# A change to a kernel

A Trainium2 kernel in raw Bass. Each change is traced through the code before it is run; then its result is given, and at the end why.

## The inputs

From the reference program:

~~~python
D_MODEL = 1024
BATCH = 1
SEQ = 1024
DEPTH = 1
DEC_BATCH = 8
DEC_SEQ = 1
PAST_LEN = 8192
PAGE_SIZE = 128
GLA_HEADS = 4
GLA_DK = 64
GLA_DV = 128
GLA_LOWRANK = 16
GLA_TAU = 16.0
GLA_CHUNK = 64
GLA_QK = GLA_HEADS * GLA_DK
GLA_V = GLA_HEADS * GLA_DV
ML_HEADS = 4
ML_D = 128
ML_CHUNK = 64
ML_W = ML_HEADS * ML_D
S5_GROUP = 16
S5_GROUPS = 32
S5_P = 64
S5_WIDTH = S5_GROUP * S5_GROUPS
MEM_LEN = 256
X_HEADS = 4
X_DH = D_MODEL // X_HEADS
D_FF = 2816
CONV_W = 3
EPS = 1e-6
NEG_BIG = -1e30
IN_SPLIT_SIZES = (GLA_QK, GLA_QK, GLA_V, GLA_V, GLA_LOWRANK,
                  ML_W, ML_W, ML_W, ML_W, ML_HEADS, ML_HEADS,
                  S5_WIDTH, D_MODEL, D_MODEL, D_MODEL)
W_IN_COLS = sum(IN_SPLIT_SIZES)
kernel_name = 'hybrid_gla_mlstm_s5_decoder_step'
~~~

The reference program's inputs, by name, type and shape:

~~~text
x_prompt: float32 [1, 1024, 1024]
x_sample: float32 [8, 1, 1024]
mem_prompt: float32 [1, 256, 1024]
cache_mem_k: float32 [1, 8, 256, 4, 256]
cache_mem_v: float32 [1, 8, 256, 4, 256]
state_gla: float32 [1, 8, 4, 64, 128]
state_mlstm_c: float32 [1, 8, 4, 128, 128]
state_mlstm_n: float32 [1, 8, 4, 128]
state_mlstm_m: float32 [1, 8, 4]
state_s5_re: float32 [1, 8, 32, 64]
state_s5_im: float32 [1, 8, 32, 64]
state_ffn_conv: float32 [1, 8, 2, 5632]
norm_mix: float32 [1, 1024]
w_in: float32 [1, 1024, 7192]
w_gla_alpha: float32 [1, 16, 256]
b_gla_alpha: float32 [1, 256]
gla_head_norm: float32 [1, 512]
b_mlstm_i: float32 [1, 4]
b_mlstm_f: float32 [1, 4]
mlstm_head_norm: float32 [1, 512]
s5_lam_re: float32 [1, 32, 64]
s5_lam_im: float32 [1, 32, 64]
s5_log_dt: float32 [1, 32]
s5_b_re: float32 [1, 32, 64, 16]
s5_b_im: float32 [1, 32, 64, 16]
s5_c_re: float32 [1, 32, 16, 64]
s5_c_im: float32 [1, 32, 16, 64]
s5_d: float32 [1, 512]
s5_w_glu: float32 [1, 512, 512]
w_branch_a: float32 [1, 512, 1024]
w_branch_b: float32 [1, 512, 1024]
w_branch_c: float32 [1, 512, 1024]
w_out: float32 [1, 1024, 1024]
norm_cross: float32 [1, 1024]
norm_mem: float32 [1, 1024]
w_cq: float32 [1, 1024, 1024]
w_ck: float32 [1, 1024, 1024]
w_cv: float32 [1, 1024, 1024]
w_co: float32 [1, 1024, 1024]
norm_ffn: float32 [1, 1024]
w_ffn_up: float32 [1, 1024, 5632]
ffn_conv_w: float32 [1, 3, 5632]
ffn_conv_b: float32 [1, 5632]
w_ffn_down: float32 [1, 2816, 1024]
norm_final: float32 [1024]
~~~

## The kernel

This version passes the check below. Parts that the changes do not touch are left out, as marked.

~~~python
import concourse.bass as bass
from concourse import mybir
from contextlib import ExitStack
import math
import numpy as np
F32 = mybir.dt.float32
F32R = mybir.dt.float32r
U8 = mybir.dt.uint8
ACT = mybir.ActivationFunctionType
ALU = mybir.AluOpType
AX = mybir.AxisListType
D = 1024
T = 1024
B = 8
N = T + B
TG, NTG = 344, 3
KT = D // 128
# ... lines 18 to 20 left out
MEM = 256
# ... lines 22 to 42 left out
G_OUT = G_GATE + 24
G_CQ, G_CO = G_OUT + 8, G_OUT + 16
# ... lines 45 to 51 left out
O_WPL = O_WL + 8192
O_TMP = O_WPL + N * 4
O_RB = O_TMP + 2 * N * 4
O_GT = O_RB + N * 4
O_ROWS = O_GT + N * 4
# ... lines 57 to 69 left out
FILLED = len(FILL_SLAB)
# ... lines 71 to 87 left out
def program(nc, I, O):
    ctx = ExitStack()
    with ctx:
# ... lines 91 to 95 left out
        ps = ctx.enter_context(nc.psum_tensor("ps", [128, 8, 512], F32))
# ... lines 97 to 113 left out
        CF = cst("CF", [128, 5, 128])
        IDENT, MASKNEG, ONES, PSW = (CF[:, k, :] for k in (0, 2, 3, 4))
# ... lines 116 to 130 left out
        def two(k):
            return ps[:, k:k + 2, :].rearrange("p a (c i) -> p (a c) i", i=128)
# ... lines 133 to 136 left out
        acc_ready, acc_free = sem("acc_ready"), [sem("acc_free0"), sem("acc_free1")]
# ... lines 138 to 145 left out
        def sp_weights(sp):
# ... lines 147 to 158 left out
            with sp.Fori(0, (N_SLABS - first) // 2) as i:
                for s in range(2):
                    sp.wait_ge(w_lo, i * 2 + s + first - 1)
                    src = I["wslabs"][bass.ds(i * 2 + s + first, 1)].rearrange("a p k m -> (a p) k m")
# ... lines 163 to 251 left out
        def pe_first(pe, n0, g0, ks, xl=None):
# ... lines 253 to 298 left out
        def act_norm(act, k, ks, width, hi=None):
# ... lines 300 to 405 left out
        def pe_mem(pe):
# ... lines 407 to 409 left out
            def keys(n, s):
                pe.wait_ge(w_lo, n + 1)
                split_product(pe, [ps[:, 3 * s, 0:MEM]], s, lambda k, t: MEMH[:, k, :],
                              lambda k, t: MEML[:, k, :], 0, KT).then_inc(acc_ready, 1)
# ... lines 414 to 836 left out
        def pool_glu(pool):
            for m in range(2, 4):
                pool.wait_ge(acc_ready, GR_GLU + m - 1)
                pool.dma_start(WPL[:, m % 2], I["wplain"][m]).then_inc(wp_loaded[m % 2], 16)
        def pool_store_yc(pool):
            pool.wait_ge(glu_out, 4)
            pool.dma_start(I["yc"], YC[:]).then_inc(yc_stored, 16)
            pool.dma_start(MQT, I["spill"][0:4].rearrange("h p n -> p h n")).then_inc(mq_in, 16)
# ... lines 845 to 848 left out
        def act_headnorm_root(act, k):
            act.wait_ge(hn_sum, k + 1)
            nc.scalar.activation(RB[:, 0:4 * B], ps[:, 6, 0:4 * B], ACT.Sqrt, bias=EPSC, scale=1.0 / 128).then_inc(hn_rms, 1)
        def pe_headnorm(pe, k):
            pe.wait_ge(hn_sq, k + 1)
            pe.matmul(ps[:, 6, 0:4 * B], ONES, TMP[:, 0, 0:4 * B], start=True, stop=True).then_inc(hn_sum, 1)
# ... lines 855 to 877 left out
        BCOL = nxt("BCOL", [128, NCH, 4])
# ... lines 879 to 902 left out
        def pool_mlstm(pool):
            for h in range(4):
# ... lines 905 to 907 left out
                pool.dma_start(CS[:, :, :], I["c0"][h]).then_inc(ml_cs_in, 16)
# ... lines 909 to 914 left out
            pool.dma_start(GVT[:, :, :], I["spill"][12:16].rearrange("h p n -> p h n")).then_inc(gl_in, 16)
            pool.dma_start(GQT[:, :, :], I["spill"][8:10].rearrange("h p n -> p h n")).then_inc(gl_in, 16)
            pool.dma_start(GKT[:, :, :], I["spill"][10:12].rearrange("h p n -> p h n")).then_inc(gl_in, 16)
            pool.dma_start(O["n_s"], NS[:, :, :]).then_inc(ml_out, 16)
            pool.dma_start(O["m"], MOUT[:, :]).then_inc(ml_out, 16)
        def act_mlstm(act, st):
            act.wait_ge(ml_x, 1)
            st.link(nc.scalar.activation(R[3][:, :], R[3][:, :], ACT.Exp, scale=-1.0))
            nc.scalar.activation(R[3][:, :], R[3][:, :], ACT.Ln, bias=1.0).then_inc(ml_l1, 1)
# ... lines 924 to 926 left out
            nc.scalar.activation(ROWS[64:68, 0:T], R[2][:, 0:T], ACT.Exp).then_inc(ml_rows, 1)
            nc.scalar.activation(R[4][:, 0:T], R[4][:, 0:T], ACT.Exp, scale=-1.0).then_inc(ml_rows, 1)
            nc.scalar.activation(R[5][:, 0:T], R[5][:, 0:T], ACT.Exp).then_inc(ml_rows, 1)
            nc.scalar.activation(ROWS[64:68, T:N], R8[1][:, :], ACT.Exp).then_inc(ml_rows, 1)
            nc.scalar.activation(ROWS[0:4, T:N], R8[3][:, :], ACT.Exp).then_inc(ml_rows, 1)
            nc.scalar.activation(ROWS[32:36, T:N], R8[4][:, :], ACT.Exp).then_inc(ml_rows, 1)
            nc.scalar.activation(ROWS[96:100, T:N], R8[2][:, :], ACT.Exp, scale=-1.0).then_inc(ml_rows, 1)
            act_project(act, SL_MV + 2, G_MV + 2, 2, MK, 6)
            for h in range(4):
# ... lines 936 to 940 left out
                nc.scalar.activation(V1[:, :, 0:128], two(3), ACT.Copy).then_inc(ml_v, 1)
                act_fill(act, f"m{h}a")
                act.wait_ge(ml_pe, ml_at("ds", h + 1))
                for c in range(NCH):
                    nc.scalar.activation(TMP[:, 0, chunk(c)], two(3)[:, c, :], ACT.Exp,
                                         bias=BCOL[:, c, h:h + 1]).then_inc(ml_exp, 1)
                act.wait_ge(ml_pe, ml_at("eb", h + 1))
                nc.scalar.activation(EB[:, :, :].rearrange("p a b -> p (a b)"), ps[:, 7, 0:32],
                                     ACT.Copy).then_inc(ml_ebo, 1)
# ... lines 950 to 952 left out
                nc.scalar.activation(KST[:, :], ps[0:8, 7, 128:256], ACT.Copy).then_inc(ml_kst, 1)
# ... lines 954 to 958 left out
                nc.scalar.activation(DEN[:, 2, :], DEN[:, 1, :], ACT.Sqrt, bias=EPSC, scale=1.0 / 128).then_inc(ml_rt, 1)
# ... lines 960 to 974 left out
        def dve_mlstm(dve, st):
# ... lines 976 to 1015 left out
            for h in range(4):
# ... lines 1017 to 1021 left out
                nc.vector.tensor_tensor(ST[:, :, :], c8(TMP[:, 0, 0:T]), two(5), M).then_inc(ml_dve, 1)
# ... lines 1023 to 1025 left out
                nc.vector.tensor_tensor(QA[:, :, :], c8(MQT[:, h, 0:T]), two(3), M).then_inc(ml_dve, 1)
# ... lines 1027 to 1053 left out
                nc.vector.tensor_tensor(VD[:, :, :], ps[0:8, 7, 256:384].unsqueeze(1).to_broadcast([8, 8, 128]),
                                        IDENT[0:8, 0:8].unsqueeze(2).to_broadcast([8, 8, 128]), M).then_inc(ml_dve, 1)
                dve_fill(dve, f"m{h}d")
                dve.wait_ge(ml_sq, h + 1)
                nc.vector.tensor_reduce(DEN[:, 1, :], c8(TMP[:, 0, 0:T]), AX.X, AD).then_inc(ml_dve, 1)
# ... lines 1059 to 1065 left out
                nc.vector.tensor_tensor(CS[:, :, :], CS[:, :, :], two(3), AD).then_inc(ml_dve, 1)
# ... lines 1067 to 1073 left out
        def pe_mlstm(pe):
# ... lines 1075 to 1085 left out
            for h in range(4):
# ... lines 1087 to 1125 left out
                pe.wait_ge(ml_dve, ml_did("ks", h + 1))
                pe.transpose(ps[0:8, 7, 128:256], KS[:, :], IDENT)
                pe.transpose(ps[0:8, 7, 256:384], MVT[:, h, T:N], IDENT).then_inc(ml_pe, 1)
# ... lines 1129 to 1145 left out
        def gated(m0_g, sl, base_m, func, tiles):
# ... lines 1147 to 1153 left out
            def dve_part(dve, m):
                dve.wait_ge(ml_gate, base_m + m + 1)
                dve.sem_inc(acc_free[(m0_g + m) % 2], 1)
                nc.vector.tensor_tensor(tiles[:, m, :], tiles[:, m, :], TMP[:, m % 2, :], ALU.mult).then_inc(ml_y, 1)
# ... lines 1158 to 1160 left out
        def pool_store_yb(pool):
            pool.wait_ge(ml_y, 4)
            pool.dma_start(I["yb"], MQT).then_inc(yb_stored, 16)
# ... lines 1164 to 1192 left out
        def pool_gla(pool):
            pool.wait_ge(ml_out, 160)
            pool.wait_ge(hn_done, 4)
            for hp in range(2):
# ... lines 1197 to 1199 left out
                pool.dma_start(GS[:, :, :], I["gs0"][hp]).then_inc(gl_gs, 16)
# ... lines 1201 to 1206 left out
            pool.dma_start(RAWC[:], I["yc"]).then_inc(yc_in, 16)
        def act_gla_decay(act, st):
            act.wait_ge(ml_dve, ml_did("qn", 4))
            for hp in range(2):
                act.wait_ge(gl_a, hp + 1)
                nc.scalar.activation(t3(AX_[:, hp, :]), acc(hp), ACT.Identity, bias=BALPHA[:, hp:hp + 1]).then_inc(gl_x, 1)
            act_headnorm_square(act, MQT)
            act_headnorm_root(act, 0)
            for hp in range(2):
                act.wait_ge(gl_abs, hp + 1)
                st.link(nc.scalar.activation(LX[:, hp, :], LX[:, hp, :], ACT.Exp, scale=-1.0))
                nc.scalar.activation(LX[:, hp, :], LX[:, hp, :], ACT.Ln, bias=1.0).then_inc(gl_ln, 1)
            for m in range(4):
                mo_act(act, m)
        def act_gla(act, st):
            def start(hp):
                act.wait_ge(gl_kdx, hp + 1)
                nc.scalar.activation(QT[:, :], QT[:, :], ACT.Exp).then_inc(gl_kde, 1)
                ends = GB[:, hp, 0:T].rearrange("p (c i) -> p c i", i=128)[:, :, 127]
                nc.scalar.activation(EG[:, 0:8], ends, ACT.Exp).then_inc(gl_eg, 1)
                nc.scalar.activation(EG[:, 8:16], GB[:, hp, T:N], ACT.Exp).then_inc(gl_eg, 1)
            start(0)
            for hp in range(2):
# ... lines 1230 to 1232 left out
                nc.scalar.activation(VTOK[:, :, :], four(3), ACT.Copy).then_inc(gl_v, 1)
                act_fill(act, f"g{hp}a")
                act.wait_ge(gl_tr, 2 * hp + 2)
                nc.scalar.activation(KD[:, :, :], two(3), ACT.Copy).then_inc(gl_kdt, 1)
# ... lines 1237 to 1239 left out
                for l in range(1, LEVELS):
# ... lines 1241 to 1243 left out
                    nc.scalar.activation(q_[:, :, 1, :], q_[:, :, 1, :], ACT.Exp).then_inc(gl_e, 1)
                    nc.scalar.activation(k_[:, :, 0, :], k_[:, :, 0, :], ACT.Exp).then_inc(gl_e, 1)
                    act_fill(act, f"g{hp}{l - 1}")
                act.wait_ge(gl_p, LEVELS * hp + LEVELS)
                nc.scalar.activation(QT[:, :], GB[:, hp, 0:T], ACT.Exp).then_inc(gl_qe, 1)
# ... lines 1249 to 1252 left out
                nc.scalar.activation(GMS[:, :], GMS[:, :], ACT.Sqrt, bias=EPSC, scale=1.0 / 128).then_inc(gl_rt, 1)
                act_fill(act, f"g{hp}o")
                act.wait_ge(gl_ot, hp + 1)
                for h2 in range(2):
                    nc.scalar.activation(GVT[:, 2 * hp + h2, 0:T].rearrange("p (c i) -> p c i", i=128),
                                         two(3 + 2 * h2), ACT.Copy, scale=GLAN[:, 2 * hp + h2:2 * hp + h2 + 1]).then_inc(gl_oo, 1)
                act.wait_ge(gl_os, hp + 1)
                nc.scalar.activation(GVT[:, 2 * hp:2 * hp + 2, T:N], ps[:, 7, 384:400].rearrange("p (b h) -> p h b", h=2),
                                     ACT.Copy).then_inc(gl_oso, 1)
# ... lines 1262 to 1289 left out
        def dve_gla(dve, st):
# ... lines 1291 to 1311 left out
            for hp in range(2):
# ... lines 1313 to 1324 left out
                for h2 in range(2):
                    if h2 or hp:
                        dve.wait_ge(gl_kv, 2 * hp + h2)
                    nc.vector.tensor_tensor(GVD[:, :, :],
                                            ps[0:8, 7, 128 + 128 * h2:256 + 128 * h2].unsqueeze(1).to_broadcast([8, 8, 128]),
                                            IDENT[0:8, 0:8].unsqueeze(2).to_broadcast([8, 8, 128]), M).then_inc(gl_vd, 1)
# ... lines 1331 to 1334 left out
                nc.vector.tensor_tensor(GS[:, :, :], GS[:, :, :], two(5), AD).then_inc(gl_sn, 1)
# ... lines 1336 to 1377 left out
                nc.vector.tensor_reduce(GMS[:, :], ATT[:, :, :], AX.X, AD).then_inc(gl_ms, 1)
# ... lines 1379 to 1397 left out
        def pe_gla(pe):
            pe.wait_ge(acc_free[1], (G_MO + 4) // 2)
            pe.wait_ge(gl_in, 48)
            for hp in range(2):
# ... lines 1402 to 1404 left out
                for h2 in range(2):
                    for c in range(NCH):
                        last = pe.transpose(two(3 + 2 * h2)[:, c, :], GVT[:, 2 * hp + h2, chunk(c)], IDENT)
                last.then_inc(gl_tr, 1)
                pe.transpose(ps[0:8, 7, 0:128], GKT[:, hp, T:N], IDENT)
                for h2 in range(2):
                    last = pe.transpose(ps[0:8, 7, 128 + 128 * h2:256 + 128 * h2], GVT[:, 2 * hp + h2, T:N], IDENT)
                last.then_inc(gl_kt8, 1)
                if hp == 0:
                    pe.wait_ge(acc_free[0], (G_MO + 5) // 2)
# ... lines 1415 to 1417 left out
                for c in range(NCH):
                    last = pe.transpose(two(3)[:, c, :], QT[:, chunk(c)], IDENT)
# ... lines 1420 to 1438 left out
                for l in range(LEVELS):
# ... lines 1440 to 1445 left out
                    for c in range(NCH):
                        for h2 in range(2):
                            pr = slice(64 * h2, 64 * h2 + 64)
                            last = pe.matmul(two(3 + 2 * h2)[:, c, :], k_[pr, chunk(c)], q_[pr, chunk(c)],
# ... lines 1450 to 1454 left out
                for h2 in range(2):
                    for c in range(NCH):
                        pe.matmul(two(3 + 2 * h2)[:, c, :], ATT[:, h2 * 8 + c, :], VTOK[:, h2 * 8 + c, :],
                                  start=True, stop=False)
                        last = pe.matmul(two(3 + 2 * h2)[:, c, :], QT[:, chunk(c)], SZ[:, c, h2, :], start=False, stop=True)
                last.then_inc(gl_o, 1)
                for b_ in range(B):
# ... lines 1462 to 1465 left out
                for c in range(16):
                    last = pe.transpose(four(3)[:, c, :], VTOK[:, c, :], IDENT)
# ... lines 1468 to 1481 left out
        def act_part_hi(act, b, ks):
            for k in ks:
                nc.scalar.activation(YHS[b][:, k, :], RAWS[b][:, k, :], ACT.Copy).then_inc(yh_ready, 1)
        def dve_part_lo(dve, b, ks):
            for k in ks:
# ... lines 1487 to 1489 left out
        def pool_gates(pool):
# ... lines 1491 to 1493 left out
            for j in range(24):
                if j >= 2:
                    pool.wait_ge(z_sig, j - 1)
                pool.dma_start(ZS[:, j % 2, :], I["spill"][16 + j]).then_inc(z_in[j % 2], 16)
        def pe_gates(pe):
            for b in range(3):
                pe.wait_ge(yl_ready, 4 * b + 4)
                with pe.Fori(0, 2) as i:
                    for p in range(2):
                        n, g = SL_GATE + 4 * b + p, G_GATE + 8 * b + 2 * p
                        pe.wait_ge(w_lo, i * 2 + (n + 1))
                        for s in range(2):
                            pe.wait_ge(acc_free[(g + s) % 2], i * 2 + (g + s) // 2)
# ... lines 1507 to 1520 left out
        def act_gates(act):
            act.wait_ge(ml_y, 8)
            act.wait_ge(acc_ready, G_GATE)
            act.dma_start(RAWB[:], I["yb"]).then_inc(yb_in, 16)
            for b in range(3):
                for p in range(4):
# ... lines 1527 to 1536 left out
                    if b == 1 and p in (0, 1):
                        act.wait_ge(acc_ready, G_GATE + 8)
                        if p == 0:
                            act.dma_start(XR[:, 0:4, :], I["xT"][:, 0:4, :]).then_inc(x_again, 16)
# ... lines 1541 to 1543 left out
                    if b == 2:
                        if p == 3:
                            act.wait_ge(x_again, 16)
                            act.dma_start(XR[:, 4:8, :], I["xT"][:, 4:8, :]).then_inc(x_again, 16)
                        for m in range(2 * p, 2 * p + 2):
                            act.wait_ge(gate_slots, 16 + m + 1)
                            nc.scalar.activation(XH[:, m, :], MG[:, m, :], ACT.Copy).then_inc(xh_ready, 1)
        def dve_gates(dve):
            dve.wait_ge(gl_out, 64)
            for b in range(3):
                for p in range(4):
                    n, g = SL_GATE + 4 * b + p, G_GATE + 8 * b + 2 * p
                    for s in range(2):
                        j, slot, tmp, mg = 8 * b + 2 * p + s, (g + s) % 2, TMP[:, s, :], MG[:, 2 * p + s, :]
                        dve.wait_ge(acc_ready, g + s + 1)
                        dve.wait_ge(z_sig, j + 1)
                        nc.vector.tensor_tensor(t3(tmp if b else mg), t3(tmp), acc(slot), ALU.mult).then_inc(acc_free[slot], 1)
                        dve.wait_ge(acc_free[slot], (g + s) // 2 + 1)
                        if b:
                            nc.vector.tensor_tensor(mg, mg, tmp, ALU.add).then_inc(gate_slots, 1)
                        else:
                            dve.sem_inc(gate_slots, 1)
                    dve_lo(dve, n + 2, n % 2)
                    if b == 0 and p in (1, 2):
                        dve_part_lo(dve, 1, range(2 * p - 2, 2 * p))
                    if b == 1 and p in (0, 1):
                        dve_part_lo(dve, 2, range(2 * p, 2 * p + 2))
                    if b == 2:
                        for m in range(2 * p, 2 * p + 2):
# ... lines 1573 to 1580 stand in the diff
                dve.wait_ge(xh_ready, KT * ks + kt + 1)
                nc.vector.tensor_tensor(lo[:, kt, :], src[:, kt, :], XH[:, kt, :].bitcast(F32),
                                        ALU.subtract).then_inc(xl_ready, 1)
        def low(name, shape, first, dt=F32):
            assert first + math.prod(shape[1:]) <= 2 * KT * N, name
            return at(name, shape, O_XH + 4 * first, dt)
        XN, XN7 = area("XN", [128, KT - 1, 2, N], 8 * N, F32R), low("XN7", [128, 2, N], 0, F32R)
        def next_hi(m):
            return XN[:, m, 0, :] if m < KT - 1 else XN7[:, 0, :]
        def next_lo(m):
            return XN[:, m, 1, :] if m < KT - 1 else XN7[:, 1, :]
        def next_hi_cols(k, t):
            return next_hi(k)[:, t * TG:(t + 1) * TG]
        def next_lo_cols(k, t):
            return next_lo(k)[:, t * TG:(t + 1) * TG]
        def act_next(act, n0, g0, k, ks, gain):
            for m in range(KT):
                g = g0 + m
                act.wait_ge(acc_free[g % 2], g // 2 + 1)
                nc.scalar.activation(next_hi(m), XR[:, m, :], ACT.Copy,
# ... lines 1601 to 1603 left out
        def dve_next(dve, st, n0, g0, k, ks, gain, rest=None):
            st.link(nc.vector.memset(SS[:, :], 0.0))
            for m in range(KT):
# ... lines 1607 to 1611 left out
                nc.vector.tensor_tensor(t3(x), t3(x), acc(g % 2), ALU.add).then_inc(acc_free[g % 2], 1)
                dve.wait_ge(acc_free[g % 2], g // 2 + 1)
                dve.wait_ge(xh_ready, KT * ks + m + 1)
# ... lines 1615 to 1619 left out
        def pe_entry(pe, n0, g0, k, ks):
            for s in range(2):
                g = g0 + s
                pe.wait_ge(w_lo, n0 + s + 1)
                pe.wait_ge(acc_free[g % 2], g // 2)
                for kt in range(KT):
                    if s == 0:
                        pe.wait_ge(xl_ready, KT * ks + kt + 1)
                    last = split_step(pe, banks(g % 2), (n0 + s) % 2, next_hi_cols, next_lo_cols, kt, kt, KT)
                    if s == 0 and kt == 6:
# ... lines 1630 to 1634 left out
                    if s == 1 and kt == 2:
# ... lines 1636 to 1639 left out
                    if s == 1 and kt == 5:
                        pe.wait_ge(norm_act, 2 * k + 2)
                        pe.matmul(ps[:, 6, 0:B], ONES, SS[:, T:N], start=True, stop=True).then_inc(norm_tail, 1)
                last.then_inc(acc_ready, 1)
        def act_entry(act, k):
            act.wait_ge(norm_pe, 2 * k + 1)
            nc.scalar.activation(NRM[:, 0:9], ps[:, 6, 0:9], ACT.Sqrt, bias=EPSC, scale=1.0 / D).then_inc(norm_act, 1)
            act.wait_ge(norm_pe, 2 * k + 2)
            nc.scalar.activation(RB[:, 0:T].rearrange("p (a b) -> p a b", b=512), ps[:, 6:8, :],
                                 ACT.Copy).then_inc(norm_act, 1)
            act.wait_ge(norm_tail, k - 1)
            nc.scalar.activation(RB[:, T:N], ps[:, 6, 0:B], ACT.Copy).then_inc(norm_rb, 1)
        def pe_out(pe):
            for s in range(2):
                n, g = SL_OUT + s, G_OUT + s
                pe.wait_ge(w_lo, n + 1)
                pe.wait_ge(acc_free[g % 2], g // 2)
# ... lines 1657 to 1667 left out
        QXF = low("QXF", [128, KT * N], 8 * N)
        QX = QXF[:, :].rearrange("p (k n) -> p k n", n=N)
        MK2, MV2 = low("MK2", [128, KT, MEM], 2 * N), low("MV2", [128, 2, D], 2 * N + 2048)
        SMX = low("SMX", [128, 4, 16], 2 * N + 4096)
        SM32 = low("SM32", [128, 4], 2 * N + 4160)
        S32 = low("S32", [128, MEM], 2 * N + 4168)
        DIA = (low("DIA0", [128, 32, 32], 2 * N + 4424), at("DIA1", [128, 32, 32], O_WPL))
        XLO = low("XLO", [128, KT, N], 8 * N, F32R)
        def own_rows(x):
            return bass.AP(x.tensor, x.offset, [x.ap[0], [40, 4], [4, 2], [1, 4]])
        def diagonal(k):
            return DIA[k][:, :, :].rearrange("p a b -> p (a b)")[:, 0:1024:33]
        CACHES, CACHE7 = area("CACHES", [128, B - 1, 2048], 8 * N), low("CACHE7", [128, 2048], 0)
        def cache(b):
            return CACHES[:, b] if b < B - 1 else CACHE7[:]
        PA = (at("PA0", [128, 4, MEM], O_TMP), at("PA1", [128, 4, MEM], O_RB))
        PT = (at("PT0", [128, 4, 2, 128], O_TMP + N * 4), at("PT1", [128, 4, 2, 128], O_ROWS))
        mem_again, ck_in, cv_in = sem("mem_again"), [sem(f"ck_in{b}") for b in range(2)], [sem(f"cv_in{b}") for b in range(2)]
        x_s, x_max, x_exp, x_pn, x_t, x_tc, x_o, x_oc = (sem("x_s"), sem("x_max"), sem("x_exp"), sem("x_pn"),
# ... lines 1687 to 1693 stand in the diff
            pool.wait_ge(acc_ready, G_OUT + KT)
            pool.wait_ge(mem_kv_out, 32)
            pool.dma_start(MK2[:], O["mem_k"]).then_inc(mem_again, 16)
            pool.dma_start(MV2[:], O["mem_v"]).then_inc(mem_again, 16)
            pool.wait_ge(acc_ready, G_CQ + KT)
            for b in range(1, B, 2):
                pool.dma_start(cache(b), I["ck"][b]).then_inc(ck_in[1], 16)
            pool.wait_ge(y_s, 1)
            for b in range(1, B, 2):
                pool.dma_start(cache(b), I["cv"][b]).then_inc(cv_in[1], 16)
# ... lines 1704 to 1775 stand in the diff
            act_entry(act, 2)
            with act.Fori(0, KT // 2) as i:
                for s in range(2):
                    act.wait_ge(acc_ready, i * 2 + (G_CQ + s + 1))
                    act_hi(act, None, (SL_CQ + s) % 2, i * 16 + 16 * ((SL_CQ + s) // 2 + 2), None)
# ... lines 1781 to 1821 stand in the diff
            dve_norm_diag(dve, st, 2, N)
            for k in range(2):
                L(nc.vector.memset(DIA[k][:, :, :], 0.0))
            dve.wait_ge(norm_rb, 1)
            with dve.Fori(0, KT // 2) as i:
                for s in range(2):
                    g = G_CQ + s
                    dve.wait_ge(acc_ready, i * 2 + (g + 1))
                    nc.vector.scalar_tensor_tensor(out=t3(QXF[:, bass.ts(i * 2 + s, N)]), in0=acc(g % 2),
                                                   scalar=256.0 ** -0.5, in1=t3(RB[:, :]), op0=ALU.mult,
                                                   op1=ALU.mult).then_inc(acc_free[g % 2], 1)
                    dve_lo(dve, i * 2 + (SL_CQ + s + 2), (SL_CQ + s) % 2)
            dve.wait_ge(acc_free[(G_CQ + 7) % 2], (G_CQ + 7) // 2 + 1)
            dve.wait_ge(acc_free[(G_CQ + 6) % 2], (G_CQ + 6) // 2 + 1)
            for dh in range(2):
# ... lines 1837 to 1850 stand in the diff
                nc.vector.tensor_scalar(SMX[:, :, t % 2], SMX[:, :, 4 + t % 2], -1.0, None, ALU.mult).then_inc(x_max, 1)
                dve.wait_ge(x_exp, 4 * t + 4)
                L(nc.vector.reciprocal(SMX[:, :, 6 + t % 2], SMX[:, :, 2 + t % 2]))
                nc.vector.tensor_tensor(PA[t % 2][:, :, :], PA[t % 2][:, :, :],
                                        SMX[:, :, 6 + t % 2:7 + t % 2].to_broadcast([128, 4, MEM]), ALU.mult).then_inc(x_pn, 1)
            dve_split(dve, 4, QX, XLO)
            dve_next(dve, st, SL_CO, G_CO, 3, 5, 3)
        HH = low("HH", [128, 2, 2, N], 2 * N, F32R)
        HL = low("HL", [128, 2, 2, N], 6 * N, F32R)
        UB = low("UB", [128, 2, N + 2], 10 * N)
        CA = low("CA", [128, 2, N], 10 * N + 2072)
        FW = low("FW", [128, 4 * 2 * NF], 10 * N + 2072 + 2 * N)
        FB = low("FB", [128, 2 * NF, 2, B], 10 * N + 2072 + 2 * N + 176)
        UPS = low("UPS", [128, 2 * NF, 10], 10 * N + 2072 + 2 * N + 176 + 704)
        ffn_in, u_slots, f_conv, f_silu, f_mul, f_hi, f_lo = (sem("ffn_in"), sem("u_slots"), sem("f_conv"),
                                                               sem("f_silu"), sem("f_mul"), sem("f_hi"), sem("f_lo"))
        y_ready, y_stored, f_stored = sem("y_ready"), sem("y_stored"), sem("f_stored")
        def pool_ffn(pool):
            pool.wait_ge(acc_ready, G_CO + KT)
            pool.dma_start(FW[:], I["ffn_w"]).then_inc(ffn_in, 16)
            pool.dma_start(FB[:], I["ffn_buf"]).then_inc(ffn_in, 16)
            pool.dma_start(O["buf1"], I["buf1"]).then_inc(f_stored, 16)
# ... lines 1873 to 1879 left out
        def pe_ffn(pe):
            def up(i, n, g, per_n, per_g, first=0):
                for k in range(first, 4):
                    pe.wait_ge(w_lo, i * per_n + (n + k + 1))
                    pe.wait_ge(acc_free[(g + k) % 2], i * (per_g // 2) + (g + k) // 2)
                    split_product(pe, banks((g + k) % 2), (n + k) % 2, next_hi_cols, next_lo_cols, 0, KT).then_inc(acc_ready, 1)
            def down(i, n, g, buf, h_need, per_n, per_g, per_h):
                pe.wait_ge(f_lo, i * per_h + h_need)
                for s in range(2):
                    pe.wait_ge(w_lo, i * per_n + (n + s + 1))
                    for m in range(4):
                        gg = g + 4 * s + m
                        pe.wait_ge(acc_free[gg % 2], i * (per_g // 2) + gg // 2)
# ... lines 1893 to 1905 left out
        def act_ffn(act, st):
# ... lines 1907 to 1910 left out
            def product_hi(i, tile, k, buf, per_t):
                act.wait_ge(f_mul, i * (per_t // 2) + ((tile + k) // 2 + 1))
                nc.scalar.activation(HH[:, buf, k // 2, :], TMP[:, 1, :], ACT.Copy).then_inc(f_hi, 1)
# ... lines 1914 to 1933 left out
            for m in range(KT):
                g = G_FFN + 124 + m
                act.wait_ge(acc_free[g % 2], g // 2 + 1)
                act_square(act, 36 + m - 1, None, XR[:, m, :], m % 2, N)
            act_norm(act, 4, 6, N)
        def dve_ffn(dve, st):
# ... lines 1940 to 1977 left out
            def up(i, n, g, tile, c2, buf, per_n, per_g, per_t, whole):
                for k in range(4):
                    dve.wait_ge(acc_ready, i * per_g + (g + k + 1))
                    dve.wait_ge(u_slots, i * per_t + (tile + k + 1))
                    nc.vector.tensor_tensor(t3(UB[:, k % 2, 2:N + 2]), acc((g + k) % 2), t3(RB[:, :]),
                                            M).then_inc(acc_free[(g + k) % 2], 1)
                    dve_lo(dve, i * per_n + (n + k + 2), (n + k) % 2)
                    dve.wait_ge(acc_free[(g + k) % 2], i * (per_g // 2) + ((g + k) // 2 + 1))
# ... lines 1986 to 1992 left out
            def down(i, n, g, tile, c2, buf, per_n, per_g, per_t):
                for m in range(8):
# ... lines 1995 to 1997 left out
                    nc.vector.tensor_tensor(t3(x), t3(x), acc(gg % 2), AD).then_inc(acc_free[gg % 2], 1)
                    if m == 0:
                        conv_now(i, c2, 3, per_t)
                    elif m == 1:
                        conv_one_back(i, c2, 3, per_t)
                    elif m == 2:
                        conv_two_back(i, c2, 3, per_t)
                    elif m == 3:
                        dve_lo(dve, i * per_n + (n + 2), n % 2)
                    elif m == 4:
                        product(i, tile, 3, per_t)
                    elif m == 5:
# ... lines 2010 to 2021 left out
            for m in range(KT):
# ... lines 2023 to 2025 left out
                nc.vector.tensor_tensor(t3(x), t3(x), acc(g % 2), AD).then_inc(acc_free[g % 2], 1)
                dve_sum(dve, KT * 4 + m, False, m % 2, N, 36 + m)
            dve_norm_diag(dve, st, 4, N)
            for kt in range(KT):
                nc.vector.scalar_tensor_tensor(out=XR[:, kt, :], in0=XR[:, kt, :], scalar=GAIN[:, 4, kt:kt + 1],
                                               in1=RB[:, :], op0=M, op1=M).then_inc(y_ready, 1)
        def sp_final(sp):
            for kt in range(KT):
                sp.wait_ge(y_ready, kt + 1)
                sp.dma_start(O["y"][:, kt, :], XR[:, kt, :]).then_inc(y_stored, 16)
# ... lines 2036 to 2107 left out
def lay_out(x):
# ... lines 2109 to 2121 left out
    sizes = (256, 256, 512, 512, 16, 512, 512, 512, 512, 4, 4, 512, D, D, D)
# ... lines 2123 to 2127 left out
    special = z((D, 128), np.float32)
# ... lines 2129 to 2192 left out
    a["gs0"] = f["state_gla"][0].reshape(B, 2, 128, 128).transpose(1, 2, 0, 3)
    a["ck"] = f["cache_mem_k"][0].reshape(B, MEM, 4, 2, 128).transpose(0, 4, 2, 3, 1).reshape(B, 128, 2048)
    a["cv"] = f["cache_mem_v"][0].reshape(B, 2, 128, D).transpose(0, 2, 1, 3).reshape(B, 128, 2048)
# ... lines 2196 to 2198 left out
    a["ffn_buf"] = buf.reshape(B, 2, 2 * NF, 128).transpose(3, 2, 1, 0)
    a["buf1"] = buf[:, 1].reshape(128, -1)
    return {k: np.ascontiguousarray(v) for k, v in a.items()}
_OUT = {"y": (128, KT, N), "mem_k": (128, KT, MEM), "mem_v": (128, 2, D), "s5_state": (128, 32, 9),
        "c_s": (4, 128, B, 128), "c_p": (4, 128, 129), "n_s": (128, 4, B), "m": (4, 9),
        "gs_s": (2, 128, B, 128), "gs_p": (2, 128, 2, 128), "up_state": (128, 2 * NF, 10),
        "buf1": (128, B * 2 * FF // 128)}
def tensors(nc, arrays):
    I = {k: nc.dram_tensor(f"in_{k}", v.shape, mybir.dt.from_np(v.dtype), kind="ExternalInput").ap()
         for k, v in arrays.items()}
    O = {k: nc.dram_tensor(f"out_{k}", s, F32, kind="ExternalOutput").ap() for k, s in _OUT.items()}
    for k in ("yb", "yc"):
        I[k] = nc.dram_tensor(f"scratch_{k}", (128, 4, N), F32, kind="Internal").ap()
    I["spill"] = nc.dram_tensor("scratch_spill", (FILLED, 128, N), F32, kind="Internal").ap()
    return I, O
def returned(r):
    y = r["y"].transpose(1, 0, 2).reshape(D, N).T
    y_p, y_s = y[None, :T], y[T:, None]
# ... lines 2217 to 2226 left out
    s_gla = r["gs_s"].transpose(2, 0, 1, 3).reshape(1, B, 4, 64, 128)
# ... lines 2228 to 2231 left out
    s_conv = np.stack([r["buf1"].reshape(B, 2 * FF), up[2:]], 1)[None]
    out = (y_p, y_s, p_gla, p_c, p_n, p_m, p_re, p_im, p_conv, p_k, p_v, s_gla, s_c, s_n, s_m, s_re, s_im, s_conv)
    return tuple(np.ascontiguousarray(v) for v in out)
def kernel(**inputs):
# ... lines 2236 to 2239 left out
    I, O = tensors(nc, arrays)
    program(nc, I, O)
    r = run(nc, [{f"in_{k}": v for k, v in arrays.items()}], core_ids=[0]).results[0]
    return returned({k: r[f"out_{k}"] for k in _OUT})
~~~

## The check

Each version is built for the chip and then run in the instruction-level simulator with its race detector on. The run must end, and the outputs must be finite and agree with the reference within bounds. A version can fail by a data race, a semaphore race, a deadlock, NaN or inf, wrong values, a read of memory that it has not written, or a refusal by the build. The simulator fills memory that was never written with NaN and refuses most reads of bytes that still belong to an earlier tile.

## Change 1, to the kernel above

~~~diff
--- before.py
+++ after.py
@@ -1573,8 +1573,8 @@
                             dve.wait_ge(xh_ready, KT * 2 + m + 1)
                             nc.vector.tensor_tensor(XL[:, m, :], MG[:, m, :], XH[:, m, :].bitcast(F32),
                                                     ALU.subtract).then_inc(xl_ready, 1)
-        def act_split(act, ks, src):
-            for kt in range(KT):
+        def act_split(act, ks, src, kts):
+            for kt in kts:
                 nc.scalar.activation(XH[:, kt, :], src[:, kt, :], ACT.Copy).then_inc(xh_ready, 1)
         def dve_split(dve, ks, src, lo):
             for kt in range(KT):
@@ -1687,7 +1687,13 @@
                                                           sem("x_t"), sem("x_tc"), sem("x_o"), sem("x_oc"))
         y_s, y_q, y_max, y_exp, y_p = sem("y_s"), sem("y_q"), sem("y_max"), sem("y_exp"), sem("y_p")
         y_pt, y_pc, y_o, y_oc, y_ot = sem("y_pt"), sem("y_pc"), sem("y_o"), sem("y_oc"), sem("y_ot")
-        HALF = 4
+        MID = 3
+        def first_bank(t):
+            return (6, 0)[t % 2] if t <= MID else (0, 6)[t % 2]
+        def out_bank(t):
+            return 6 if t == 7 else 4
+        def score_bank(t, h):
+            return ps[:, first_bank(t) + h // 2, (h % 2) * 256:(h % 2) * 256 + 256]
         def xlo_cols(k, t):
             return XLO[:, k, t * TG:(t + 1) * TG]
         def pool_cross(pool):
@@ -1704,72 +1710,92 @@
         def pe_cross(pe):
             pe_entry(pe, SL_CQ, G_CQ, 2, 3)
             pe_project(pe, SL_CQ + 2, G_CQ + 2, KT - 2, next_hi_cols, next_lo_cols)
+            pe.wait_ge(mem_again, 32)
+            def scores(t, heads):
+                for h in heads:
+                    for dh in range(2):
+                        last = pe.matmul(score_bank(t, h), QX[:, 2 * h + dh, t * 128:t * 128 + 128], MK2[:, 2 * h + dh, :],
+                                         start=(dh == 0), stop=(dh == 1))
+                if 3 in heads:
+                    last.then_inc(x_s, 1)
+            def transposes(t):
+                pe.wait_ge(x_pn, t + 1)
+                if t:
+                    pe.wait_ge(x_tc, t)
+                if t == MID + 2:
+                    pe.wait_ge(y_pc, 2)
+                for h in range(4):
+                    for mh in range(2):
+                        last = pe.transpose(two(2)[:, 2 * h + mh, :], PA[t % 2][:, h, mh * 128:mh * 128 + 128], IDENT)
+                last.then_inc(x_t, 1)
+            def outputs(t, heads):
+                pe.wait_ge(x_tc, t + 1)
+                if t:
+                    pe.wait_ge(x_oc, t)
+                for h in heads:
+                    for dv in range(2):
+                        for mh in range(2):
+                            c = h * 256 + dv * 128
+                            last = pe.matmul(two(out_bank(t))[:, 2 * h + dv, :], MV2[:, mh, c:c + 128], PT[t % 2][:, h, mh, :],
+                                             start=(mh == 0), stop=(mh == 1))
+                return last
+            def cached(heads, bank, offset):
+                for h in heads:
+                    for x in range(2):
+                        for e in range(2):
+                            for j in range(4):
+                                b, c = 2 * j + e, offset(h, x)
+                                last = pe.matmul(ps[32 * j:32 * j + 32, bank, 0:256], DIA[x][:, b * 4 + h, :],
+                                                 cache(b)[:, c:c + 256], start=(h + x + e == 0),
+                                                 stop=(h == 3 and x == 1 and e == 1))
+                return last
+            def keys(h, dh):
+                return (h * 2 + dh) * 256
+            def values(h, mh):
+                return mh * D + h * 256
+            pe.wait_ge(acc_free[0], (G_CQ + KT - 1) // 2)
+            pe.wait_ge(acc_free[1], (G_CQ + KT - 2) // 2)
+            scores(0, range(0, 3))
             evacuated(pe, G_CQ + KT)
-            pe.wait_ge(mem_again, 32)
-            def scores(t):
-                if t >= 2:
-                    pe.wait_ge(x_exp, 4 * (t - 1))
-                b0 = (0, 6)[t % 2]
-                for h in range(4):
-                    out = ps[:, b0 + h // 2, (h % 2) * 256:(h % 2) * 256 + 256]
-                    for dh in range(2):
-                        last = pe.matmul(out, QX[:, 2 * h + dh, t * 128:t * 128 + 128], MK2[:, 2 * h + dh, :],
-                                         start=(dh == 0), stop=(dh == 1))
-                last.then_inc(x_s, 1)
-            def tiles(lo, hi):
-                scores(lo)
-                for t in range(lo, hi):
-                    if t + 1 < hi:
-                        scores(t + 1)
-                    pe.wait_ge(x_pn, t + 1)
-                    if t:
-                        pe.wait_ge(x_tc, t)
-                    for h in range(4):
-                        for mh in range(2):
-                            last = pe.transpose(two(2)[:, 2 * h + mh, :], PA[t % 2][:, h, mh * 128:mh * 128 + 128], IDENT)
-                    last.then_inc(x_t, 1)
-                    pe.wait_ge(x_tc, t + 1)
-                    if t:
-                        pe.wait_ge(x_oc, t)
-                    for h in range(4):
-                        for dv in range(2):
-                            for mh in range(2):
-                                c = h * 256 + dv * 128
-                                last = pe.matmul(two(4)[:, 2 * h + dv, :], MV2[:, mh, c:c + 128], PT[t % 2][:, h, mh, :],
-                                                 start=(mh == 0), stop=(mh == 1))
-                    last.then_inc(x_o, 1)
-            tiles(0, HALF)
-            for k in range(2):
-                pe.wait_ge(ck_in[k], 64)
-            pe.wait_ge(y_q, 2)
-            for h in range(4):
-                for dh in range(2):
-                    for e in range(2):
-                        for j in range(4):
-                            b, c = 2 * j + e, (h * 2 + dh) * 256
-                            last = pe.matmul(ps[32 * j:32 * j + 32, 0, 0:256], DIA[dh][:, b * 4 + h, :], cache(b)[:, c:c + 256],
-                                             start=(h + dh + e == 0), stop=(h == 3 and dh == 1 and e == 1))
-            last.then_inc(y_s, 1)
-            pe.wait_ge(y_p, 1)
-            for mh in range(2):
-                last = pe.transpose(ps[:, 1, mh * 128:mh * 128 + 128], S32[:, mh * 128:mh * 128 + 128], IDENT)
-            last.then_inc(y_pt, 1)
-            pe.wait_ge(y_pc, 2)
-            tiles(HALF, 8)
+            scores(0, range(3, 4))
+            for t in range(8):
+                if t < MID or MID < t < 7:
+                    if t >= 1:
+                        pe.wait_ge(x_exp, 4 * t)
+                    if t == MID + 1:
+                        pe.wait_ge(y_exp, 1)
+                    scores(t + 1, range(0, 2))
+                    transposes(t)
+                    scores(t + 1, range(2, 4))
+                    outputs(t, range(4)).then_inc(x_o, 1)
+                elif t == MID:
+                    for k in range(2):
+                        pe.wait_ge(ck_in[k], 64)
+                    pe.wait_ge(y_q, 2)
+                    pe.wait_ge(x_exp, 4 * t)
+                    cached(range(0, 2), 7, keys)
+                    transposes(t)
+                    pe.wait_ge(x_exp, 4 * t + 4)
+                    scores(t + 1, range(4))
+                    outputs(t, range(4)).then_inc(x_o, 1)
+                    cached(range(2, 4), 7, keys).then_inc(y_s, 1)
+                if t == MID + 1:
+                    pe.wait_ge(y_p, 1)
+                    for mh in range(2):
+                        last = pe.transpose(ps[:, 2, mh * 128:mh * 128 + 128], S32[:, mh * 128:mh * 128 + 128], IDENT)
+                    last.then_inc(y_pt, 1)
+            pe.wait_ge(x_exp, 4 * 7)
             for k in range(2):
                 pe.wait_ge(cv_in[k], 64)
-            for h in range(4):
-                for mh in range(2):
-                    for e in range(2):
-                        for j in range(4):
-                            b, c = 2 * j + e, mh * D + h * 256
-                            last = pe.matmul(ps[32 * j:32 * j + 32, 0, 0:256], DIA[mh][:, b * 4 + h, :], cache(b)[:, c:c + 256],
-                                             start=(h + mh + e == 0), stop=(h == 3 and mh == 1 and e == 1))
-            last.then_inc(y_o, 1)
+            cached(range(0, 3), 0, values)
+            transposes(7)
+            cached(range(3, 4), 0, values).then_inc(y_o, 1)
+            outputs(7, range(0, 2)).then_inc(x_o, 1)
             pe.wait_ge(y_oc, 1)
             for dv in range(2):
                 last = pe.transpose(ps[:, 1, dv * 128:dv * 128 + 128], S32[:, dv * 128:dv * 128 + 128], IDENT)
             last.then_inc(y_ot, 1)
+            outputs(7, range(2, 4)).then_inc(x_o, 1)
             pe_first(pe, SL_CO, G_CO, 4, xlo_cols)
             pe_project(pe, SL_CO + 2, G_CO + 2, KT - 2, xh_cols, xlo_cols)
         def act_cross(act, st):
@@ -1781,41 +1807,51 @@
             act.wait_ge(mem_again, 32)
             for b in range(0, B, 2):
                 act.dma_start(cache(b), I["ck"][b]).then_inc(ck_in[0], 16)
-            for t in range(8):
-                if t == HALF:
-                    act.wait_ge(y_s, 1)
-                    for b in range(0, B, 2):
-                        act.dma_start(cache(b), I["cv"][b]).then_inc(cv_in[0], 16)
-                    act.wait_ge(y_max, 1)
-                    nc.scalar.activation(S32[:, :], ps[:, 0, 0:256], ACT.Exp, bias=SM32[:, 0:1],
-                                         accum_out=SM32[:, 1:2]).then_inc(y_exp, 1)
-                    act.wait_ge(y_pt, 1)
-                    for mh in range(2):
-                        nc.scalar.activation(diagonal(mh).rearrange("p (j e h) -> p j e h", e=2, h=4),
-                                             own_rows(ps[:, 1, mh * 128:mh * 128 + 128]), ACT.Copy).then_inc(y_pc, 1)
+            def exps(t):
                 act.wait_ge(x_max, t + 1)
                 if t >= 2:
                     act.wait_ge(x_t, t - 1)
-                b0 = (0, 6)[t % 2]
                 for h in range(4):
-                    nc.scalar.activation(PA[t % 2][:, h, :], ps[:, b0 + h // 2, (h % 2) * 256:(h % 2) * 256 + 256],
-                                         ACT.Exp, bias=SMX[:, h, t % 2:t % 2 + 1],
+                    nc.scalar.activation(PA[t % 2][:, h, :], score_bank(t, h), ACT.Exp, bias=SMX[:, h, t % 2:t % 2 + 1],
                                          accum_out=SMX[:, h, 2 + t % 2:3 + t % 2]).then_inc(x_exp, 1)
+            def turned(t):
                 act.wait_ge(x_t, t + 1)
                 if t >= 2:
                     act.wait_ge(x_o, t - 1)
                 nc.scalar.activation(PT[t % 2][:, :, :, :].rearrange("p h m t -> p (h m) t"), two(2), ACT.Copy).then_inc(x_tc, 1)
+            exps(0)
+            for t in range(7):
+                if t == MID + 2:
+                    act.wait_ge(y_pt, 1)
+                    for mh in range(2):
+                        nc.scalar.activation(diagonal(mh).rearrange("p (j e h) -> p j e h", e=2, h=4),
+                                             own_rows(ps[:, 2, mh * 128:mh * 128 + 128]), ACT.Copy).then_inc(y_pc, 1)
+                turned(t)
+                exps(t + 1)
                 act.wait_ge(x_o, t + 1)
                 nc.scalar.activation(QX[:, :, t * 128:t * 128 + 128], two(4), ACT.Copy).then_inc(x_oc, 1)
+                if t == MID:
+                    act.wait_ge(y_max, 1)
+                    nc.scalar.activation(S32[:, :], ps[:, 7, 0:256], ACT.Exp, bias=SM32[:, 0:1],
+                                         accum_out=SM32[:, 1:2]).then_inc(y_exp, 1)
+                    for b in range(0, B, 2):
+                        act.dma_start(cache(b), I["cv"][b]).then_inc(cv_in[0], 16)
+            turned(7)
             act.wait_ge(y_o, 1)
             nc.scalar.activation(S32[:, :], ps[:, 0, 0:256], ACT.Copy).then_inc(y_oc, 1)
+            act.wait_ge(x_o, 8)
+            nc.scalar.activation(QX[:, 0:4, 7 * 128:T], two(6)[:, 0:4, :], ACT.Copy).then_inc(x_oc, 1)
             act.wait_ge(y_ot, 1)
             for dv in range(2):
                 nc.scalar.activation(QX[:, :, T:N].rearrange("p (h d) (j e) -> p d j e h", d=2, e=2)[:, dv],
                                      own_rows(ps[:, 1, dv * 128:dv * 128 + 128]), ACT.Copy).then_inc(y_oc, 1)
             act.wait_ge(y_oc, 3)
             act.wait_ge(x_oc, 8)
-            act_split(act, 4, QX)
+            act_split(act, 4, QX, range(0, 1))
+            act.wait_ge(x_o, 9)
+            nc.scalar.activation(QX[:, 4:8, 7 * 128:T], two(6)[:, 4:8, :], ACT.Copy).then_inc(x_oc, 1)
+            act.wait_ge(x_oc, 9)
+            act_split(act, 4, QX, range(1, KT))
             act_next(act, SL_CO, G_CO, 3, 5, 3)
         def dve_cross(dve, st):
             L = st.link
@@ -1837,14 +1873,14 @@
                 nc.vector.tensor_copy(diagonal(dh).rearrange("p (b h) -> p b h", h=4),
                                       QX[:, :, T:N].rearrange("p (h d) b -> p d b h", d=2)[:, dh]).then_inc(y_q, 1)
             for t in range(8):
-                if t == HALF:
+                if t == MID + 2:
                     dve.wait_ge(y_s, 1)
-                    L(nc.vector.tensor_reduce(SM32[:, 2:3], ps[:, 0, 0:256], AX.X, ALU.max))
+                    L(nc.vector.tensor_reduce(SM32[:, 2:3], ps[:, 7, 0:256], AX.X, ALU.max))
                     nc.vector.tensor_scalar(SM32[:, 0:1], SM32[:, 2:3], -1.0, None, ALU.mult).then_inc(y_max, 1)
                     dve.wait_ge(y_exp, 1)
                     L(nc.vector.reciprocal(SM32[:, 3:4], SM32[:, 1:2]))
                     nc.vector.tensor_scalar(S32[:, :], S32[:, :], SM32[:, 3:4], None, ALU.mult).then_inc(y_p, 1)
-                b0 = (0, 6)[t % 2]
+                b0 = first_bank(t)
                 dve.wait_ge(x_s, t + 1)
                 L(nc.vector.tensor_reduce(SMX[:, :, 4 + t % 2], ps[:, b0:b0 + 2, :].rearrange("p a (h m) -> p (a h) m", m=256),
                                           AX.X, ALU.max))
~~~

### Trace

1. Diff in order.
- `act_split` takes `kts`.
- `HALF` goes; `MID = 3`, `first_bank`, `out_bank` and `score_bank` arrive (banks 0/1 or 6/7).
- `pe_cross` is reordered: `scores`, `transposes`, `outputs`, `cached`; query 0's scores start before `evacuated`; cached keys go to bank 7, cached values to bank 0, the first S32 transpose to bank 2; tile 7's outputs go to banks 6 and 7, with two `x_o` increments.
- `act_cross`: `exps`, `turned`, the last copies in halves, the split in two parts.
- `dve_cross`: the cached softmax moves to t = 5 and reads bank 7.

2. `act_split`. XH[kt] is still written in kt order with one `xh_ready` each: range(0,1) then range(1,8) gives 8. The visible call with ks = 4 is updated. No other caller is printed.

3. Banks. `first_bank` for t = 0..7 is 6,0,6,0,0,6,0,6. Transposes use 2 and 3, outputs 4 and 5, and tile 7's outputs 6 and 7.

4. Early scores. `scores(0, range(0, 3))` reads QX k = 0..5 before `evacuated`. Has DVE written them? The waits are `acc_free[0]` >= (G_CQ+7)//2 and `acc_free[1]` >= (G_CQ+6)//2. Use g frees its slot at g//2+1. G_CQ even: offsets 4 and 5 give G/2+3 on slots 0 and 1; the waits ask G/2+3 on each. G_CQ odd: offset 5 is on slot 0 with (G+7)/2, offset 4 on slot 1 with (G+5)/2; the waits ask exactly those. Covered for both parities. DVE may still write k = 6 and 7, which are disjoint bytes. Head 3 follows `evacuated`, whose body is left out but which took this role before.

5. Banks 6 and 7 at that moment. `act_entry` reads them for RB, then increments `norm_rb`; DVE waits `norm_rb` before its first `scalar_tensor_tensor`. The acc_free wait therefore orders those reads before the scores. MK2 is covered by `mem_again` 32, now ahead of the scores.

6. Trips t = 0, 1, 2. t = 0: scores(1) to banks 0/1 after `evacuated`; transposes(0) wait x_pn 1; outputs(0) wait x_tc 1. ACT runs exps(0), turned(0), exps(1), then x_o 1. exps(1) needs x_max 2, hence x_s 2, issued before outputs(0): no cycle. t = 1: x_exp 4, scores(2) into 6/7, last read by exps(0). t = 2: x_exp 8, scores(3) into 0/1, last read by exps(1). PA[t%2] is rewritten after x_t t-1, PT[t%2] after x_o t-1. Each holds for the buffer's use two tiles back.

7. Trip t = 3. x_exp 12 means exps(2) left banks 6/7, so `cached(range(0, 2), 7, keys)` may write bank 7. transposes(3), x_exp 16, scores(4) into 0/1 after exps(3), outputs(3), then heads 2 and 3 of the keys and `y_s`. Does something between clear bank 7's written bits? The Trainium skill's PSUM page says first_mm clears only its own bank and quadrants; the matmuls between go to banks 0-5. `start` is true at h = x = e = 0 for each j, one per quadrant. The sum survives the split.

8. Could t = 3 to 5 close a cycle? PE at t = 4 waits `y_exp`. ACT: turned(3), exps(4) (x_max 5 from x_s 5, already issued), x_o 4, copy x_oc 4, y_max. DVE: t = 4 reaches x_exp 20, x_pn 5, then t = 5 waits y_s, gives y_max, waits y_exp. None of these needs PE past `y_s`. ACT gives y_exp; PE writes scores(5) into 6/7 after both readers of bank 7. DVE gives y_p before it waits x_s 6. PE issues transposes(4), rest of scores(5), outputs(4), then waits y_p.

9. S32 transpose into bank 2. Was turned(4) done reading? outputs(4) waited x_tc 5, so yes. ACT at t = 5 waits y_pt, writes the diagonals with y_pc 2, then runs turned(5), which needs x_t 6. PE's transposes(5) wait y_pc 2. At that point PE has issued half of scores(6) after x_exp 20, into banks 0/1 freed by exps(4). ACT does not need x_s 7 before y_pc. No cycle, no overlap; the old key diagonals were last read before y_s.

10. The cv loads. The removed `act.wait_ge(y_s, 1)` ordered ACT's DMA over the ck bytes. Now ACT has waited `y_max`, which DVE raises only after its own wait for y_s; the order is carried. Pool still waits y_s. Four loads per semaphore give 64.

11. Tail. t = 6: x_exp 24, scores(7) into 6/7 after exps(5). After the loop x_exp 28 frees banks 0/1 from exps(6); cached values enter bank 0 in two parts, with only transposes(7) into 2/3 between. DIA's new diagonals are ordered by y_pc 2. transposes(7) waits x_pn 8, which DVE gives after x_exp 32, so banks 6/7 are free for outputs(7). x_tc 8 and x_oc 7 are reached: copies t = 0..6 give 7.

12. Halves. Heads 0,1 are `two(6)` indices 0..3, bank 6; heads 2,3 are bank 7. ACT copies bank 6 after x_o 8 while PE writes bank 1, then bank 7. ACT takes y_o, S32 copy, x_o 8, y_ot; PE produces y_o, x_o 8, waits y_oc 1, then y_ot, x_o 9. No cycle. Bank 1 was last read by exps(6).

13. Does the early XH[0] write hit live data? With N = 1032 it covers low words 0..1031. CACHE7 is 0..2047, already read at y_o; MK2 starts at 2064, MV2 at 4112, which outputs(7, 2..3) still reads: untouched. XH[0] reads QX[0], complete by x_oc 8 and y_oc 3. DVE's in-place XLO[0] lies over QX[0] only, disjoint from the 4:8 copy. The other slices overlap MV2, S32, SMX and DIA0, but follow x_o 9 and x_oc 9, by which time PE has finished with them and DVE's last SMX use preceded x_pn 8.

14. `pe_first` writes accumulator banks. Its interior is left out, but its operand from XLO depends on xh_ready of ks = 4, now first raised after y_oc 3 and x_oc 8, so ACT's reads of banks 0-5 are over. Only the bank 7 copy follows that release, outside 0-5, which the earlier entry code separates from 6 and 7.

15. Forecast. Legality is unchanged: the same matmul and transpose shapes, and the same activation shapes but for tile 7's copy in halves. The riskiest new access is the cached sum held in bank 7 across tiles 3 and 4, closed by x_exp 12 before and y_exp after; next is the early XH[0] write, closed by y_o, y_oc 3 and x_oc 8. No fault was found; the version should pass, with residual doubt in the left-out helpers.

Verdict before the run: it passes the check (chance of passing: 88 in 100).

### Result

The version passed the check. It also gave the right result on a Trainium2 chip.

## Why change 1 passed

A near version failed with a data race:

~~~text
PsumBankConflict: PSUM bank conflict (core 0): PE WRITE(ps) and the earlier Activation READ(ps) both use PSUM bank 5, partitions 0-31, and nothing orders them: the earlier instruction is Activation instruction #535 and engine PE is only synchronized with Activation instructions through #534.
Prior Instruction I-2452 : ACT Activation wait:S[x_o]>=9 out=[dt.float32@QXF_171_set+5024:[[8256, 128], [1032, 4], [1, 128]]] in=[dt.float32@ps_set+2560:[[4096, 128], [1, 512]], 0, 1, 0] func=ActivationFunctionType.Copy  update:S[x_oc]++1
[cut]
~~~

From that version to this one:

~~~diff
--- before.py
+++ after.py
@@ -1691,4 +1691,6 @@
         def first_bank(t):
             return (6, 0)[t % 2] if t <= MID else (0, 6)[t % 2]
+        def out_bank(t):
+            return 6 if t == 7 else 4
         def score_bank(t, h):
             return ps[:, first_bank(t) + h // 2, (h % 2) * 256:(h % 2) * 256 + 256]
@@ -1735,5 +1737,5 @@
                         for mh in range(2):
                             c = h * 256 + dv * 128
-                            last = pe.matmul(two(4)[:, 2 * h + dv, :], MV2[:, mh, c:c + 128], PT[t % 2][:, h, mh, :],
+                            last = pe.matmul(two(out_bank(t))[:, 2 * h + dv, :], MV2[:, mh, c:c + 128], PT[t % 2][:, h, mh, :],
                                              start=(mh == 0), stop=(mh == 1))
                 return last
@@ -1839,5 +1841,5 @@
             nc.scalar.activation(S32[:, :], ps[:, 0, 0:256], ACT.Copy).then_inc(y_oc, 1)
             act.wait_ge(x_o, 8)
-            nc.scalar.activation(QX[:, 0:4, 7 * 128:T], two(4)[:, 0:4, :], ACT.Copy).then_inc(x_oc, 1)
+            nc.scalar.activation(QX[:, 0:4, 7 * 128:T], two(6)[:, 0:4, :], ACT.Copy).then_inc(x_oc, 1)
             act.wait_ge(y_ot, 1)
             for dv in range(2):
@@ -1848,5 +1850,5 @@
             act_split(act, 4, QX, range(0, 1))
             act.wait_ge(x_o, 9)
-            nc.scalar.activation(QX[:, 4:8, 7 * 128:T], two(4)[:, 4:8, :], ACT.Copy).then_inc(x_oc, 1)
+            nc.scalar.activation(QX[:, 4:8, 7 * 128:T], two(6)[:, 4:8, :], ACT.Copy).then_inc(x_oc, 1)
             act.wait_ge(x_oc, 9)
             act_split(act, 4, QX, range(1, KT))
~~~

The place most open to failure is the late copy of tile 7, heads 2 and 3. `act_split(act, 4, QX, range(0, 1))` now raises `xh_ready` before that copy, so the next projection can start while ACT still has PSUM to read. The kernel before the change was protected because `act.wait_ge(x_oc, 8)`, covering the whole last copy, preceded every split.

In the near version `outputs` wrote `two(4)` and the late copy read `two(4)[:, 4:8, :]`, which is bank 5. The message names that read: `ps_set+2560` is 5 times 512, `QXF_171_set+5024` is 4 times 1032 plus 896, and it waits `S[x_o]>=9`. PE was synchronized only through #534, likely the first split activation, while the copy was #535. The PE write is likely in `pe_first`, whose body is left out.

Here `return 6 if t == 7 else 4` puts those heads in bank 7, and the late copy reads `two(6)[:, 4:8, :]`. The early start then meets no outstanding read in its banks.

The deciding rule is in the message: two engines on one bank and the same partitions need an order. The Trainium skill's PSUM page states it per bank and 32-partition quadrant, even for different addresses.

The trace in hindsight. Step 14 decided it: it saw that `xh_ready` is "first raised after y_oc 3 and x_oc 8" and that "Only the bank 7 copy follows that release", the very copy the near run caught when it sat in bank 5. Step 14 rests on left-out lines for the banks that `pe_first` writes; the message supports bank 5 as one, and the pass settles that the bank 7 copy meets no conflict in the simulator. Step 4 took `evacuated` on its former role, its body being left out. The pass also settles the doubt about left-out helpers in step 15.

To carry over. When a split copy lets the first part release the next product early, list the PSUM reads that remain after that release and check that their banks are outside those the released matmuls write.
